# Even 384/384/320 column segments for the conv and mix phases, with the mixed prompt/sample segment split into pieces on the vector engine in conv

A Trainium2 kernel in raw Bass, reviewed for correctness before it was run.

## The reference

~~~python
import jax, jax.numpy as jnp
from jax import lax
import numpy as np
D_MODEL = 1024
BATCH = 1
SEQ = 1024
DEPTH = 1
DEC_BATCH = 8
DEC_SEQ = 8
PAST_LEN = 1024
PAGE_SIZE = 128
HEAD_DIM = 64
HEADS_PER_GROUP = 4
WINDOWS = (128, 512, 2048)
DILATIONS = (1, 4, 16)
N_GROUPS = len(WINDOWS)
N_ATTN_HEADS = N_GROUPS * HEADS_PER_GROUP
ATTN_WIDTH = N_ATTN_HEADS * HEAD_DIM
ATTN_OUT = HEADS_PER_GROUP * HEAD_DIM
ATTN_SCALE = HEAD_DIM ** -0.5
ROPE_THETA = 10000.0
CONV_WIDTH = 768
CONV_K = 3
IN_SPLITS = (ATTN_WIDTH, 2 * ATTN_WIDTH, 3 * ATTN_WIDTH,
             3 * ATTN_WIDTH + CONV_WIDTH, 3 * ATTN_WIDTH + 2 * CONV_WIDTH,
             3 * ATTN_WIDTH + 3 * CONV_WIDTH, 3 * ATTN_WIDTH + 3 * CONV_WIDTH + D_MODEL)
IN_WIDTH = 3 * ATTN_WIDTH + 3 * CONV_WIDTH + 2 * D_MODEL
N_KEYS = 128
N_EXPERTS = N_KEYS * N_KEYS
PEER_HEADS = 8
PEER_TOPK = 16
PEER_KEY_DIM = 256
PEER_BLOCK = 128
NORM_EPS = 1e-6
kernel_name = 'hybrid_dilated_swa_shortconv_peer_step'
def rmsnorm(x, g):
    xf = x.astype(jnp.float32)
    y = xf * lax.rsqrt(jnp.mean(xf * xf, axis=-1, keepdims=True) + NORM_EPS)
    return (y * g.astype(jnp.float32)).astype(x.dtype)
def rope(x, pos):
    half = HEAD_DIM // 2
    inv = ROPE_THETA ** (-jnp.arange(half, dtype=jnp.float32) / half)
    ang = pos.astype(jnp.float32)[:, None] * inv[None, :]
    cos = jnp.cos(ang)[None, :, None, :]
    sin = jnp.sin(ang)[None, :, None, :]
    xf = x.astype(jnp.float32)
    x1, x2 = xf[..., :half], xf[..., half:]
    return jnp.concatenate([x1 * cos - x2 * sin, x2 * cos + x1 * sin], axis=-1).astype(x.dtype)
def dilated_attn_prompt(q, k, v, dil, n_back):
    b, t, h, dh = q.shape
    n = t // dil
    blk = n_back
    nb = -(-n // blk)
    pad = nb * blk - n
    def split(a):
        a = a.reshape(b, n, dil, h, dh).transpose(0, 2, 1, 3, 4)
        a = jnp.pad(a, ((0, 0), (0, 0), (0, pad), (0, 0), (0, 0)))
        return a.reshape(b, dil, nb, blk, h, dh)
    def with_prev(a):
        prev = jnp.pad(a[:, :, :-1], ((0, 0), (0, 0), (1, 0), (0, 0), (0, 0), (0, 0)))
        return jnp.concatenate([prev, a], axis=3)
    qb = split(q)
    kb = with_prev(split(k))
    vb = with_prev(split(v))
    s = jnp.einsum('brnqhd,brnkhd->brnhqk', qb, kb, preferred_element_type=jnp.float32) * ATTN_SCALE
    qi = jnp.arange(blk)[:, None]
    ki = jnp.arange(2 * blk)[None, :]
    dist = qi + blk - ki
    key_row = (jnp.arange(nb)[:, None, None] - 1) * blk + ki[None]
    valid = (dist >= 0)[None] & (dist <= n_back)[None] & (key_row >= 0)
    s = jnp.where(valid[None, None, :, None], s, -jnp.inf)
    m = jnp.max(s, axis=-1, keepdims=True)
    p = jnp.exp(s - m)
    den = jnp.sum(p, axis=-1, keepdims=True)
    o = jnp.einsum('brnhqk,brnkhd->brnqhd', p, vb.astype(jnp.float32)) / jnp.swapaxes(den, 3, 4)
    lse = jnp.swapaxes((m + jnp.log(den))[..., 0], 3, 4)
    o = o.reshape(b, dil, nb * blk, h, dh)[:, :, :n].transpose(0, 2, 1, 3, 4).reshape(b, t, h, dh)
    lse = lse.reshape(b, dil, nb * blk, h)[:, :, :n].transpose(0, 2, 1, 3).reshape(b, t, h)
    return o, lse
def dilated_attn_sample(q, k_new, v_new, cache_kv, dil, n_back, past_len):
    l = cache_kv.shape[1]
    s_len = q.shape[1]
    new_kv = jnp.stack([k_new, v_new], axis=2).astype(cache_kv.dtype)
    full = jnp.concatenate([cache_kv, new_kv], axis=1)
    i = jnp.arange(s_len)[:, None]
    j = jnp.arange(n_back + 1)[None, :]
    back = i - j * dil
    valid = (past_len + back) >= 0
    g = full[:, jnp.clip(l + back, 0, None)]
    s = jnp.einsum('bshd,bskhd->bshk', q, g[:, :, :, 0], preferred_element_type=jnp.float32) * ATTN_SCALE
    s = jnp.where(valid[None, :, None, :], s, -jnp.inf)
    m = jnp.max(s, axis=-1, keepdims=True)
    p = jnp.exp(s - m)
    den = jnp.sum(p, axis=-1, keepdims=True)
    o = jnp.einsum('bshk,bskhd->bshd', p, g[:, :, :, 1].astype(jnp.float32)) / den
    lse = (m + jnp.log(den))[..., 0]
    return o, lse
def token_mix(h, pos, conv_prev, attend, w_in, conv_w, w_attn_o, w_conv_o, w_o):
    bsz, t, _ = h.shape
    z = h @ w_in
    q, k, v, bg, cg, hc, ga, gc = jnp.split(z, IN_SPLITS, axis=-1)
    q = rope(q.reshape(bsz, t, N_ATTN_HEADS, HEAD_DIM), pos)
    k = rope(k.reshape(bsz, t, N_ATTN_HEADS, HEAD_DIM), pos)
    v = v.reshape(bsz, t, N_ATTN_HEADS, HEAD_DIM)
    outs, lses = [], []
    for gi in range(N_GROUPS):
        sl = slice(gi * HEADS_PER_GROUP, (gi + 1) * HEADS_PER_GROUP)
        o, lse = attend(gi, q[:, :, sl], k[:, :, sl], v[:, :, sl])
        outs.append(o)
        lses.append(lse)
    wts = jax.nn.softmax(jnp.stack(lses), axis=0)
    o_attn = jnp.einsum('gbth,gbthd->bthd', wts, jnp.stack(outs)).reshape(bsz, t, ATTN_OUT).astype(h.dtype)
    u = cg * hc
    upad = jnp.concatenate([conv_prev.astype(u.dtype), u], axis=1)
    yc = conv_w[0] * upad[:, 0:t]
    for j in range(1, CONV_K):
        yc = yc + conv_w[j] * upad[:, j:j + t]
    zc = bg * yc
    mix = jax.nn.sigmoid(ga) * (o_attn @ w_attn_o) + jax.nn.sigmoid(gc) * (zc @ w_conv_o)
    return mix @ w_o, k, v, upad[:, t:]
def peer(x, w_query, sub_keys, expert_u, expert_v):
    bsz, t, d = x.shape
    n = bsz * t
    nc = -(-n // PEER_BLOCK)
    xf = jnp.pad(x.reshape(n, d), ((0, nc * PEER_BLOCK - n), (0, 0))).reshape(nc, PEER_BLOCK, d)
    half = PEER_KEY_DIM // 2
    def block(xb):
        q = (xb @ w_query).reshape(PEER_BLOCK, PEER_HEADS, 2, half)
        s1 = jnp.einsum('thd,kd->thk', q[:, :, 0], sub_keys[0], preferred_element_type=jnp.float32)
        s2 = jnp.einsum('thd,kd->thk', q[:, :, 1], sub_keys[1], preferred_element_type=jnp.float32)
        v1, i1 = lax.top_k(s1, PEER_TOPK)
        v2, i2 = lax.top_k(s2, PEER_TOPK)
        cand = (v1[..., :, None] + v2[..., None, :]).reshape(PEER_BLOCK, PEER_HEADS, PEER_TOPK * PEER_TOPK)
        cidx = (i1[..., :, None] * N_KEYS + i2[..., None, :]).reshape(PEER_BLOCK, PEER_HEADS, PEER_TOPK * PEER_TOPK)
        top_s, top_pos = lax.top_k(cand, PEER_TOPK)
        eidx = jnp.take_along_axis(cidx, top_pos, axis=-1)
        gate = jax.nn.softmax(top_s, axis=-1)
        act = jnp.einsum('td,thkd->thk', xb, expert_u[eidx], preferred_element_type=jnp.float32)
        coef = (gate * jax.nn.gelu(act)).astype(xb.dtype)
        return jnp.einsum('thk,thkd->td', coef, expert_v[eidx])
    out = lax.map(block, xf)
    return out.reshape(nc * PEER_BLOCK, d)[:n].reshape(bsz, t, d)
def decoder_layer(x, c, pos, conv_prev, attend, n1, n2, w_ada, b_ada, w_in, conv_w,
                  w_attn_o, w_conv_o, w_o, w_query, sub_keys, expert_u, expert_v):
    mod = jax.nn.silu(c) @ w_ada + b_ada
    sh1, sc1, g1, sh2, sc2, g2 = [m[:, None, :] for m in jnp.split(mod, 6, axis=-1)]
    h = rmsnorm(x, n1) * (1 + sc1) + sh1
    mo, k, v, conv_state = token_mix(h, pos, conv_prev, attend, w_in, conv_w, w_attn_o, w_conv_o, w_o)
    x = x + g1 * mo
    h = rmsnorm(x, n2) * (1 + sc2) + sh2
    x = x + g2 * peer(h, w_query, sub_keys, expert_u, expert_v)
    return x, k, v, conv_state
def setup_inputs(seed: int = 0) -> dict:
    key = jax.random.key(seed)
    ks = iter(jax.random.split(key, 32))
    def nrm(shape, scale):
        return jax.random.normal(next(ks), shape, jnp.float32) * scale
    cache_len = [min(w, PAST_LEN) for w in WINDOWS]
    return {
        'x_prompt': nrm((BATCH, SEQ, D_MODEL), 1.0),
        'x_sample': nrm((DEC_BATCH, DEC_SEQ, D_MODEL), 1.0),
        'cache_kv0': nrm((DEPTH, DEC_BATCH, cache_len[0], 2, HEADS_PER_GROUP, HEAD_DIM), 1.0),
        'cache_kv1': nrm((DEPTH, DEC_BATCH, cache_len[1], 2, HEADS_PER_GROUP, HEAD_DIM), 1.0),
        'cache_kv2': nrm((DEPTH, DEC_BATCH, cache_len[2], 2, HEADS_PER_GROUP, HEAD_DIM), 1.0),
        'state_conv': nrm((DEPTH, DEC_BATCH, CONV_K - 1, CONV_WIDTH), 1.0),
        'c_prompt': nrm((BATCH, D_MODEL), 1.0),
        'c_sample': nrm((DEC_BATCH, D_MODEL), 1.0),
        'norm1_g': 1.0 + nrm((DEPTH, D_MODEL), 0.1),
        'norm2_g': 1.0 + nrm((DEPTH, D_MODEL), 0.1),
        'norm_f_g': 1.0 + nrm((D_MODEL,), 0.1),
        'w_ada': nrm((DEPTH, D_MODEL, 6 * D_MODEL), 0.5 * D_MODEL ** -0.5),
        'b_ada': nrm((DEPTH, 6 * D_MODEL), 0.02),
        'w_in': nrm((DEPTH, D_MODEL, IN_WIDTH), D_MODEL ** -0.5),
        'conv_w': nrm((DEPTH, CONV_K, CONV_WIDTH), CONV_K ** -0.5),
        'w_attn_o': nrm((DEPTH, ATTN_OUT, D_MODEL), ATTN_OUT ** -0.5),
        'w_conv_o': nrm((DEPTH, CONV_WIDTH, D_MODEL), CONV_WIDTH ** -0.5),
        'w_o': nrm((DEPTH, D_MODEL, D_MODEL), D_MODEL ** -0.5),
        'w_query': nrm((DEPTH, D_MODEL, PEER_HEADS * PEER_KEY_DIM), D_MODEL ** -0.5),
        'sub_keys': nrm((DEPTH, 2, N_KEYS, PEER_KEY_DIM // 2), (PEER_KEY_DIM // 2) ** -0.5),
        'expert_u': nrm((DEPTH, N_EXPERTS, D_MODEL), D_MODEL ** -0.5),
        'expert_v': nrm((DEPTH, N_EXPERTS, D_MODEL), PEER_HEADS ** -0.5),
    }
def reference(x_prompt, x_sample, cache_kv0, cache_kv1, cache_kv2, state_conv, c_prompt, c_sample,
              norm1_g, norm2_g, norm_f_g, w_ada, b_ada, w_in, conv_w, w_attn_o, w_conv_o, w_o,
              w_query, sub_keys, expert_u, expert_v):
    caches = (cache_kv0, cache_kv1, cache_kv2)
    t_p = x_prompt.shape[1]
    pos_p = jnp.arange(t_p)
    pos_s = PAST_LEN + jnp.arange(x_sample.shape[1])
    yp, ys = x_prompt, x_sample
    kvp = [[] for _ in range(N_GROUPS)]
    kvs = [[] for _ in range(N_GROUPS)]
    convp, convs = [], []
    for l in range(DEPTH):
        wl = (norm1_g[l], norm2_g[l], w_ada[l], b_ada[l], w_in[l], conv_w[l], w_attn_o[l],
              w_conv_o[l], w_o[l], w_query[l], sub_keys[l], expert_u[l], expert_v[l])
        def attend_p(gi, q, k, v):
            return dilated_attn_prompt(q, k, v, DILATIONS[gi], WINDOWS[gi] // DILATIONS[gi])
        def attend_s(gi, q, k, v, l=l):
            return dilated_attn_sample(q, k, v, caches[gi][l], DILATIONS[gi],
                                       WINDOWS[gi] // DILATIONS[gi], PAST_LEN)
        conv0 = jnp.zeros((yp.shape[0], CONV_K - 1, CONV_WIDTH), yp.dtype)
        yp, kp, vp, cp = decoder_layer(yp, c_prompt, pos_p, conv0, attend_p, *wl)
        ys, ksn, vsn, cs = decoder_layer(ys, c_sample, pos_s, state_conv[l], attend_s, *wl)
        for gi in range(N_GROUPS):
            sl = slice(gi * HEADS_PER_GROUP, (gi + 1) * HEADS_PER_GROUP)
            lp = min(WINDOWS[gi], t_p)
            kvp[gi].append(jnp.stack([kp[:, t_p - lp:, sl], vp[:, t_p - lp:, sl]], axis=2))
            kvs[gi].append(jnp.stack([ksn[:, :, sl], vsn[:, :, sl]], axis=2))
        convp.append(cp)
        convs.append(cs)
    y_prompt = rmsnorm(yp, norm_f_g)
    y_sample = rmsnorm(ys, norm_f_g)
    return (y_prompt, y_sample,
            jnp.stack(kvp[0]), jnp.stack(kvp[1]), jnp.stack(kvp[2]), jnp.stack(convp),
            jnp.stack(kvs[0]), jnp.stack(kvs[1]), jnp.stack(kvs[2]), jnp.stack(convs))
_drawn_inputs = setup_inputs
def setup_inputs(seed=0):
    import zlib
    import numpy as np
    out = dict(_drawn_inputs(seed))
    spreads = {}
    factors = {'cache_kv0': 4.717, 'cache_kv1': 4.689, 'cache_kv2': 6.475, 'norm2_g': 2.784}
    for name, (base, spread) in spreads.items():
        noise = np.random.default_rng([zlib.crc32(name.encode()), seed]).standard_normal(out[name].shape)
        drawn = base * np.exp(spread * noise) if base else spread * noise
        out[name] = __import__('jax').numpy.asarray(drawn.astype(out[name].dtype))
    for name, factor in factors.items():
        out[name] = (out[name] * factor).astype(out[name].dtype)
    return out
~~~

## The kernel before

This version passed the check below.

Parts that the change does not touch are left out, as marked.

~~~python
from contextlib import ExitStack
import concourse.bass as bass
import numpy as np
from concourse import mybir
F32 = mybir.dt.float32
BF16 = mybir.dt.bfloat16
U32 = mybir.dt.uint32
ALU = mybir.AluOpType
ACT = mybir.ActivationFunctionType
AX = mybir.AxisListType.X
P = 128
D = 1024
DC = D // P
SEQ = 1024
NSEQ = 8
NEW = 8
NS = NSEQ * NEW
TOK = SEQ + NS
PT = SEQ // P
NT = PT + 1
PAST = 1024
HD = 64
WINDOWS = (128, 512, 2048)
DILS = (1, 4, 16)
CACHE = tuple(min(w, PAST) for w in WINDOWS)
GROUPS = 3
SLOTS = 4
AW = GROUPS * SLOTS * HD
CW = 768
CT = CW // P
EPS = 1e-6
SCALE = HD ** -0.5
MASKED = -1e30
C_Q, C_K, C_V, C_B = 0, AW, 2 * AW, 3 * AW
C_GA = 3 * AW + 3 * CW
C_GC = C_GA + D
HEADS = 8
KEYS = 128
TOPK = 16
KD = 256
GELU = 2 * (2 / np.pi) ** 0.5
LOW = -3e38
def rows_of(t):
    return P if t < PT else NS
def constants():
    half = HD // 2
    inv = (10000.0 ** (-np.arange(half, dtype=np.float32) / half)).astype(np.float32)
    pos = np.concatenate([np.arange(SEQ), np.tile(PAST + np.arange(NEW), NSEQ)]).astype(np.float32)
# ... lines 49 to 79 left out
    return {
        "rope": rope, "pmask": pmask, "smask": smask, "ident": np.eye(P, dtype=np.float32),
        "iota16": np.tile(np.arange(TOPK, dtype=np.float32), (P, 1)),
    }
BLOCKS = tuple(min(w // P, PT - 1) + 1 for w in WINDOWS)
SBLK = 9
SNEW = SBLK * P
SCOLS = SNEW + GROUPS * NS
def key_blocks(t):
    return [(g, kb) for g in (2, 1, 0) for kb in range(max(0, t - BLOCKS[g] + 1), t + 1)]
NMASK = sum(BLOCKS)
WQKV = 384
QKV_AHEAD = 1
MASK_AT = {2: 0, 1: BLOCKS[2], 0: BLOCKS[2] + BLOCKS[1]}
def mask_block(g, t, kb):
    return MASK_AT[g] + BLOCKS[g] - 1 - (t - kb)
class Names:
# ... lines 97 to 104 left out
    def sb(self, name, shape, dt=F32):
        return self.ctx.enter_context(self.nc.sbuf_tensor(f"{self.name}_{name}", shape, dt))
    def ps(self, name, shape, dt=F32):
        return self.ctx.enter_context(self.nc.psum_tensor(f"{self.name}_{name}", shape, dt))
    def sem(self, name):
        self.spent.append(self.nc.alloc_semaphore(f"{self.name}_{name}"))
# ... lines 111 to 115 left out
ADA_W = 512
ADA_GROUPS = 6 * D // ADA_W
ADA_FIRST = 2 * D // ADA_W
NQ = 1 + NSEQ
# ... lines 120 to 126 left out
def ada(nc, io, keep):
    with ExitStack() as ctx:
        n = Names(nc, ctx, "ada")
        W, NG = ADA_W, ADA_FIRST
# ... lines 131 to 175 left out
        def _(dve):
            dve.wait_ge(exp_done, 1)
            dve.tensor_scalar(e[:], e[:], 1.0, None, ALU.add).then_inc(silu_done, 1)
            dve.wait_ge(silu_done, 1)
            dve.reciprocal(sc[:], e[:]).then_inc(silu_done, 1)
# ... lines 181 to 185 left out
            for g in range(NG):
                dve.wait_ge(mm_done, g + 1)
                dve.tensor_tensor(mod[:, g * W:(g + 1) * W], psM[0:NQ, g % 2, :], mod[:, g * W:(g + 1) * W],
                                  ALU.add).then_inc(added, 1)
            dve.wait_ge(added, NG)
            dve.scalar_tensor_tensor(out=mod[:, D:2 * D], in0=mod[:, D:2 * D], scalar=1.0, in1=gains[:, 0, :],
                                     op0=ALU.add, op1=ALU.mult).then_inc(scaled, 1)
def load_rows(eng, io, dst, t, col, sem):
    if t < PT:
        src = rep_rows(io["mod"], 0, 1, P, 6 * D, col, D)
    else:
        src = rep_rows(io["mod"], 1, NSEQ, NEW, 6 * D, col, D)
    return eng.dma_start(dst[0:rows_of(t), :], src).then_inc(sem, 16)
def load_qkv(eng, io, keep, g, sem):
    w_v = io["w_in"].rearrange("(c p) n -> p c n", p=P)
# ... lines 201 to 208 left out
KC = (DC, CT, DC, 2)
KC_AT = (0, DC, DC + CT, 2 * DC + CT)
# ... lines 211 to 215 left out
def norm(nc, io, keep):
    with ExitStack() as ctx:
        n = Names(nc, ctx, "norm")
        XR = 3
# ... lines 220 to 237 left out
        def _(sp):
            for t in range(NT):
                R = rows_of(t)
# ... lines 241 to 267 left out
        def keep_turned(act, t):
            R = rows_of(t)
# ... lines 270 to 274 left out
        def _(act):
            act.wait_ge(eps_set, 1)
            for t in range(NT):
                R = rows_of(t)
# ... lines 279 to 290 left out
        def _(dve):
            dve.wait_ge(rows_in, 64)
            for t in range(NT):
# ... lines 294 to 302 left out
                dve.tensor_tensor(h[0:R, t % 2, :], m[0:R, t % 2, :], shift[0:R, i, :],
                                  ALU.add).then_inc(shifted, 1)
                if t < PT:
                    at = (G0 + t) * W
                    dve.wait_ge(mm_done, t + 1)
                    dve.tensor_tensor(mod[:, at:at + W], psM[0:NQ, t % 2, :], mod[:, at:at + W],
                                      ALU.add).then_inc(mod_added, 1)
            dve.wait_ge(mod_added, PT)
            dve.scalar_tensor_tensor(out=mod[:, 4 * D:5 * D], in0=mod[:, 4 * D:5 * D], scalar=1.0,
                                     in1=keep["gains"][:, 1, :], op0=ALU.add, op1=ALU.mult).then_inc(mod_scaled, 1)
        @block.tensor
        def _(pe):
            for t in range(NT):
                R = rows_of(t)
# ... lines 317 to 330 left out
def qkv(nc, io, keep):
    with ExitStack() as ctx:
        n = Names(nc, ctx, "qkv")
        W, ROT = WQKV, 4
        HB = W // HD
        NG = 3 * AW // W
        NR = 4 * NT
        slots = [x.rearrange("p (c n) -> p c n", c=DC) for x in keep["w_qkv"]]
        RING = len(slots)
# ... lines 340 to 362 left out
        CACHE_OUT = tuple(min(x, SEQ) for x in WINDOWS)
# ... lines 364 to 386 left out
        def _(pool):
            for i in range(2 * NT, NR):
                g, t = divmod(i, NT)
                R = rows_of(t)
# ... lines 391 to 397 left out
        def _(pe):
            def turn(i):
                g, t = divmod(i, NT)
                R = rows_of(t)
# ... lines 402 to 408 left out
            for i in range(NG * NT):
                g, t = divmod(i, NT)
                R = rows_of(t)
# ... lines 412 to 425 left out
        def _(dve):
            dve.wait_ge(rope_in, 16)
            H = HD // 2
            for i in range(NR):
                g, t = divmod(i, NT)
                R = rows_of(t)
# ... lines 432 to 448 left out
                dve.tensor_tensor(rot[0:R, i % ROT, :], m1[0:R, i % 2, :], m2[0:R, i % 2, :],
                                  ALU.add).then_inc(rot_done, 1)
        @block.scalar
        def _(act):
            for i in range(NR):
                g, t = divmod(i, NT)
                R = rows_of(t)
# ... lines 456 to 461 left out
            for i in range(NR, NG * NT):
                g, t = divmod(i, NT)
                R = rows_of(t)
                at = (g - 4) * W
                dst = V[:, t, at:at + W] if t < PT else Vs[:, at:at + W]
                act.wait_ge(z_done, i + 1)
                act.activation(dst, psZ[0:R, i % 3, 0:W], ACT.Copy).then_inc(v_kept, 1)
def attend(nc, io, keep):
    with ExitStack() as ctx:
        n = Names(nc, ctx, "att")
        NI = PT * SLOTS
        NB = sum(BLOCKS)
        TR = 4
# ... lines 475 to 489 left out
        ACT_B = 2
# ... lines 491 to 509 left out
        def _(pe):
# ... lines 511 to 529 left out
            def outputs(it):
                t, h = divmod(it, SLOTS)
                bl = blocks[it]
                NBT = first[it + 1] - first[it]
# ... lines 534 to 575 left out
        def _(dve):
            def top(it):
                dve.wait_ge(scored, it + 1)
                dve.tensor_reduce(mx[:, it:it + 1], psS[:, 0:len(blocks[it]) * P], AX, ALU.max).then_inc(maxed, 1)
                dve.wait_ge(maxed, it + 1)
                dve.tensor_scalar(nm[:, it:it + 1], mx[:, it:it + 1], -SCALE, None, ALU.mult).then_inc(negated, 1)
            top(0)
            for it in range(NI):
# ... lines 584 to 589 left out
        def _(act):
            def exps(it):
                act.wait_ge(negated, it + 1)
                m = len(blocks[it]) * P
                if it >= 2:
                    act.wait_ge(turned, first[it - 1])
# ... lines 596 to 603 left out
            for it in range(NI):
                carry(act, it, lambda j: j < ACT_B, lambda out, src: act.activation(out, src, ACT.Copy))
                if it + 1 < NI:
                    exps(it + 1)
# ... lines 608 to 617 left out
def sampled(nc, io, keep):
    with ExitStack() as ctx:
        n = Names(nc, ctx, "smp")
        QB = 4
# ... lines 622 to 628 left out
        psS, psT, psO = n.ps("psS", [P, 3 * 512]), n.ps("psT", [P, 3, 512]), n.ps("psO", [P, 2, 512])
        o_rows = n.sb("o_rows", [SLOTS * NEW, QB, 256])
        k_in, v_in, mask_in = n.sems("k_loaded", 2), n.sems("v_loaded", QB), n.sem("mask_loaded")
        q_clear, q_set = n.sem("q_clear"), n.sems("q_set", QB)
# ... lines 633 to 639 left out
        BG = [1] * 4 + [2] * 4 + [0]
# ... lines 641 to 650 left out
        TB = 3
        def place_q(r, copy):
            for b in range(QB):
                for g in range(GROUPS):
                    for h in range(SLOTS):
                        lane, pair = HD * (h % 2), h // 2
                        at = b * 32 + h * NEW
                        tok = (QB * r + b) * NEW
                        copy(qz[lane:lane + HD, g, b, pair, at:at + NEW],
                             qTs[lane:lane + HD, 2 * g + pair, tok:tok + NEW]).then_inc(q_set[b], 1)
        @block.sync
        def _(sp):
            for b in range(NSEQ):
                if b >= 2:
                    sp.wait_ge(k_turned, NB6 * (b - 1))
# ... lines 666 to 683 left out
        KEPT = (NB6 * (QB + 2), NB6 * NSEQ)
        @block.tensor
        def _(pe):
# ... lines 687 to 697 left out
            def scores(b):
# ... lines 699 to 708 left out
                if q == QB - 1:
                    for g in range(GROUPS):
                        for q2 in range(QB):
                            for pair in range(2):
                                last = pe.matmul(psS[:, SNEW + g * NS:SNEW + (g + 1) * NS],
                                                 qz[:, g, q2, pair, :], kTs[:, 2 * g + pair, :],
                                                 start=(q2 == 0 and pair == 0), stop=(q2 == QB - 1 and pair == 1))
                    last.then_inc(scored, 1)
                else:
                    last.then_inc(scored_part, 1)
            def outputs(r):
                pe.wait_ge(normed, r + 1)
                for j in range(TB):
                    if j == 0:
                        pe.wait_ge(k_kept, KEPT[r])
                    for k in range(4 * j, 4 * j + 4):
                        if k < SBLK:
                            last = pe.transpose(psT[:, j, (k % 4) * P:(k % 4 + 1) * P], pr[:, k * P:(k + 1) * P],
                                                ident[:])
                        else:
                            g = k - SBLK
                            last = pe.transpose(psT[0:NS, j, (k % 4) * P:(k % 4 + 1) * P],
                                                pr[:, SNEW + g * NS:SNEW + (g + 1) * NS], ident[:])
                    last.then_inc(p_turned, 1)
                pe.wait_ge(p_kept, (TB + 1) * (r + 1))
                if r:
                    pe.wait_ge(o_kept, 4)
                RW = SLOTS * NEW
                for q in range(QB):
# ... lines 738 to 741 left out
                    for g in range(GROUPS):
                        last = pe.matmul(dst, pT[0:NS, SBLK + g, q * RW:(q + 1) * RW], Vs[:, g * 256:(g + 1) * 256],
                                         start=False, stop=(g == GROUPS - 1))
                    if q % 2:
# ... lines 746 to 752 left out
            turn_keys(0)
            for b in range(NSEQ):
                if b + 1 < NSEQ:
                    turn_keys(b + 1)
                scores(b)
# ... lines 758 to 761 left out
        def _(dve):
            def keep_keys(b):
# ... lines 764 to 767 left out
                for pair in range(2):
                    for j in range(3):
                        i = NB6 * b + 3 * pair + j
                        m = 4 if j < 2 else 1
                        dve.wait_ge(k_turned, i + 1)
                        dve.tensor_copy(kTc[:, b % 2, pair, 4 * j * P:(4 * j + m) * P],
                                        psT[:, i % 3, 0:m * P]).then_inc(k_kept, 1)
            def top(r):
                dve.wait_ge(scored, r + 1)
                dve.wait_ge(mask_in, 16 * (r + 1))
                if r:
                    dve.wait_ge(expd, r)
                dve.tensor_tensor(S[:], psS[:, 0:SCOLS], mask[:], ALU.add).then_inc(masked, 1)
                dve.wait_ge(masked, r + 1)
                dve.tensor_reduce(mx[:, r:r + 1], S[:], AX, ALU.max).then_inc(maxed, 1)
                dve.wait_ge(maxed, r + 1)
                dve.tensor_scalar(nm[:, r:r + 1], mx[:, r:r + 1], -SCALE, None, ALU.mult).then_inc(negated, 1)
            def probs(r):
                dve.wait_ge(expd, r + 1)
                dve.reciprocal(rden[:, r:r + 1], den[:, r:r + 1]).then_inc(inverted, 1)
                dve.wait_ge(inverted, r + 1)
                dve.tensor_scalar(pr[:], pr[:], rden[:, r:r + 1], None, ALU.mult).then_inc(normed, 1)
                for j in range(TB):
                    dve.wait_ge(p_turned, TB * r + j + 1)
                    if j == 0 and r:
                        dve.wait_ge(summed, r)
                    if j < 2:
                        dve.tensor_copy(pT[:, 4 * j:4 * j + 4, :].rearrange("p j c -> p (j c)"),
                                        psT[:, j, :]).then_inc(p_kept, 1)
                    else:
                        dve.tensor_copy(pT[:, 8, :], psT[:, j, 0:P]).then_inc(p_kept, 1)
                        dve.tensor_copy(pT[0:NS, 9:12, :].rearrange("p j c -> p (j c)"),
                                        psT[0:NS, j, P:4 * P]).then_inc(p_kept, 1)
            def keep_o(r):
                dve.wait_ge(summed, r + 1)
                for pair in range(2):
                    for e in range(2):
                        lane, h = HD * e, 2 * pair + e
                        src = psO[lane:lane + HD, 0, 0:QB * 64].rearrange("p (q c) -> p q c", c=64)[
                            :, :, pair * 32 + h * NEW:pair * 32 + (h + 1) * NEW]
                        at = SEQ + QB * r * NEW
                        dst = oT[lane:lane + HD, pair, at:at + QB * NEW].rearrange("p (q i) -> p q i", i=NEW)
                        dve.tensor_copy(dst, src).then_inc(o_kept, 1)
            dve.memset(qz[:], 0.0).then_inc(q_clear, 1)
            for b in range(QB + 1):
                keep_keys(b)
            top(0)
            keep_keys(QB + 1)
            probs(0)
            keep_keys(QB + 2)
            keep_o(0)
            keep_keys(QB + 3)
            top(1)
            probs(1)
            keep_o(1)
        @block.scalar
        def _(act):
            act.wait_ge(q_clear, 1)
            place_q(0, lambda out, src: act.activation(out, src, ACT.Copy))
            for r in range(2):
                act.wait_ge(negated, r + 1)
                if r:
                    act.wait_ge(p_turned, TB * r)
                act.activation(pr[:], S[:], ACT.Exp, bias=nm[:, r:r + 1], scale=SCALE,
                               accum_out=den[:, r:r + 1]).then_inc(expd, 1)
                for i in range(2):
                    act.wait_ge(weighed, 2 * r + i + 1)
                    act.activation(o_rows[:, 2 * i:2 * i + 2, :].rearrange("p q c -> p (q c)"),
                                   psO[0:SLOTS * NEW, i, :], ACT.Copy).then_inc(rows_kept, 1)
SEGS = ((0, 512), (512, 512), (SEQ, NS))
TAIL = 2 + 2 * NSEQ
def conv(nc, io, keep):
    with ExitStack() as ctx:
        n = Names(nc, ctx, "conv")
        NI = CT * 3
        w = keep["w_conv"]
        RS = 2 * NSEQ + 3
        stT = n.sb("stT", [P, CT, RS])
        spare = keep["spare"]
        up = spare[:, 0:2 * (2 + SEQ)].rearrange("p (s c) -> p s c", s=2)
        rest = spare[:, 2 * (2 + SEQ):]
        state = rest[0:RS, 0:CW]
        us = n.sb("us", [P, 2, NSEQ, 2 + NEW])
        cg, y0, y1 = n.sb("cg", [P, 2, 512]), n.sb("y0", [P, 2, 512]), n.sb("y1", [P, 2, 512])
        y2 = y0
        tail = keep["tail"]
        psZ, psT = n.ps("psZ", [P, 2, 3, 512]), n.ps("psT", [P, 1, 512])
        w_in, small_in = n.sems("w_loaded", 2), n.sem("state_loaded")
        st_turned, st_kept, z_done = n.sem("st_turned"), n.sem("st_kept"), n.sem("z")
        c_kept, padded, u_done = n.sem("c_kept"), n.sem("padded"), n.sem("u")
        y_done, gated, tail_set = n.sem("y"), n.sem("gated"), n.sem("tail_set")
        ahead = n.sem("loaded_ahead")
        hT, zT, ident = keep["hT"], keep["zT"], keep["ident"]
        block = ctx.enter_context(nc.Block())
        @block.sync
        def _(sp):
            sp.dma_start(state[0:2 * NSEQ, :], io["state_conv"]).then_inc(small_in, 16)
            sp.dma_start(state[2 * NSEQ:RS, :], io["conv_w"]).then_inc(small_in, 16)
            for j in range(2, CT):
                sp.wait_ge(z_done, 3 * (j - 1))
                load_conv(sp, io, keep, j, w_in[j % 2])
            for j in range(2):
                load_mix(sp, io, keep, j, ahead)
            sp.wait_ge(ahead, 128)
        @block.tensor
        def _(pe):
            for i in range(NI):
                j, s = divmod(i, 3)
                a, m = SEGS[s]
                if i == 1:
                    pe.wait_ge(small_in, 32)
                    for c in range(CT):
                        last = pe.transpose(psT[:, 0, c * RS:(c + 1) * RS], state[:, c * P:(c + 1) * P],
                                            ident[0:RS, 0:RS])
                    last.then_inc(st_turned, 1)
                if s == 0 and j >= 2:
                    pe.wait_ge(w_in[j % 2], 48 * (j // 2))
                if i >= 2:
                    pe.wait_ge(gated, i - 1)
                for part in (1, 2, 0):
                    for k in range(DC):
                        last = pe.matmul(psZ[:, i % 2, part, 0:m], w[:, j % 2, k, part, :], hT[:, k, a:a + m],
                                         start=(k == 0), stop=(k == DC - 1))
                last.then_inc(z_done, 1)
        @block.scalar
        def _(act):
            act.wait_ge(st_turned, 1)
            act.activation(stT[:].rearrange("p j c -> p (j c)"), psT[:, 0, 0:CT * RS], ACT.Copy).then_inc(st_kept, 1)
            for i in range(NI):
                j, s = divmod(i, 3)
                m = SEGS[s][1]
                act.wait_ge(z_done, i + 1)
                if i >= 2:
                    act.wait_ge(u_done, i - 1)
                act.activation(cg[:, i % 2, 0:m], psZ[:, i % 2, 1, 0:m], ACT.Copy).then_inc(c_kept, 1)
        @block.vector
        def _(dve):
            for s in range(2):
                dve.memset(up[:, s, 0:2], 0.0).then_inc(padded, 1)
            dve.wait_ge(padded, 2)
            dve.wait_ge(st_kept, 1)
            for i in range(NI):
                j, s = divmod(i, 3)
                a, m = SEGS[s]
                if s < 2:
                    U = lambda d: up[:, j % 2, 2 + a - d:2 + a - d + m]
                    shape = lambda ap: ap
                else:
                    U = lambda d: us[:, j % 2, :, 2 - d:2 - d + NEW]
                    shape = lambda ap: ap.rearrange("p (b i) -> p b i", i=NEW)
                    dve.tensor_copy(us[:, j % 2, :, 0:2], stT[:, j, 0:2 * NSEQ].rearrange("p (b k) -> p b k", k=2)
                                    ).then_inc(padded, 1)
                dve.wait_ge(c_kept, i + 1)
                dve.tensor_tensor(U(0), shape(cg[:, i % 2, 0:m]), shape(psZ[:, i % 2, 2, 0:m]),
                                  ALU.mult).then_inc(u_done, 1)
                dve.wait_ge(u_done, i + 1)
                dve.wait_ge(padded, 2 + j + (s == 2))
                if i >= 2:
                    dve.wait_ge(gated, i - 1)
                dve.tensor_scalar(shape(y0[:, i % 2, 0:m]), U(2), stT[:, j, 2 * NSEQ:2 * NSEQ + 1], None,
                                  ALU.mult).then_inc(y_done, 1)
                dve.wait_ge(y_done, 3 * i + 1)
                dve.scalar_tensor_tensor(out=shape(y1[:, i % 2, 0:m]), in0=U(1), scalar=stT[:, j, 2 * NSEQ + 1:2 * NSEQ + 2],
                                         in1=shape(y0[:, i % 2, 0:m]), op0=ALU.mult, op1=ALU.add).then_inc(y_done, 1)
                dve.wait_ge(y_done, 3 * i + 2)
                dve.scalar_tensor_tensor(out=shape(y2[:, i % 2, 0:m]), in0=U(0), scalar=stT[:, j, 2 * NSEQ + 2:2 * NSEQ + 3],
                                         in1=shape(y1[:, i % 2, 0:m]), op0=ALU.mult, op1=ALU.add).then_inc(y_done, 1)
                dve.wait_ge(y_done, 3 * i + 3)
                dve.tensor_tensor(zT[:, j, a:a + m], y2[:, i % 2, 0:m], psZ[:, i % 2, 0, 0:m],
                                  ALU.mult).then_inc(gated, 1)
                if s == 1:
                    dve.tensor_copy(tail[:, j, 0:2], up[:, j % 2, SEQ:SEQ + 2]).then_inc(tail_set, 1)
                if s == 2:
                    dve.tensor_copy(tail[:, j, 2:TAIL].rearrange("p (b k) -> p b k", k=2),
                                    us[:, j % 2, :, NEW:NEW + 2]).then_inc(tail_set, 1)
def mix(nc, io, keep):
    with ExitStack() as ctx:
        n = Names(nc, ctx, "mix")
        NI = DC * 3
        AT, w = KC_AT, keep["w_mix"]
        sg, br = n.sb("sg", [P, 2, 2, 512]), n.sb("br", [P, 2, 2, 512])
        psZ = n.ps("psZ", [P, 2, 4, 512])
        w_in = n.sems("w_loaded", 2)
        z_done, gates, weighed, mixed = n.sem("z"), n.sem("gates"), n.sem("weighed"), n.sem("mixed")
        hT, zT, oT, mT = keep["hT"], keep["zT"], keep["oT"], keep["mT"]
        ahead = n.sem("loaded_ahead")
        block = ctx.enter_context(nc.Block())
        @block.sync
        def _(sp):
            wo_v = io["w_o"].rearrange("(c p) n -> p c n", p=P)
            for j in range(2, DC):
                sp.wait_ge(z_done, 3 * (j - 1))
                load_mix(sp, io, keep, j, w_in[j % 2])
            sp.dma_start(keep["w_out"], wo_v).then_inc(ahead, 16)
            sp.wait_ge(ahead, 16)
        @block.tensor
        def _(pe):
            for i in range(NI):
                j, s = divmod(i, 3)
                a, m = SEGS[s]
                if s == 0 and j >= 2:
                    pe.wait_ge(w_in[j % 2], 64 * (j // 2))
                if i >= 2:
                    pe.wait_ge(weighed, 2 * (i - 1))
                for q, src in enumerate((hT, zT, hT, oT)):
                    for k in range(KC[q]):
                        last = pe.matmul(psZ[:, i % 2, q, 0:m], w[:, j % 2, AT[q] + k, :], src[:, k, a:a + m],
                                         start=(k == 0), stop=(k == KC[q] - 1))
                last.then_inc(z_done, 1)
        @block.scalar
        def _(act):
            for i in range(NI):
                m = SEGS[i % 3][1]
                act.wait_ge(z_done, i + 1)
                if i >= 2:
                    act.wait_ge(weighed, 2 * (i - 1))
                for q in range(2):
                    act.activation(sg[:, i % 2, q, 0:m], psZ[:, i % 2, 2 * q, 0:m], ACT.Sigmoid).then_inc(gates, 1)
        @block.vector
        def _(dve):
            for i in range(NI):
                j, s = divmod(i, 3)
                a, m = SEGS[s]
                dve.wait_ge(gates, 2 * (i + 1))
                if i >= 2:
                    dve.wait_ge(mixed, i - 1)
                for q in range(2):
                    dve.tensor_tensor(br[:, i % 2, q, 0:m], sg[:, i % 2, q, 0:m], psZ[:, i % 2, 2 * q + 1, 0:m],
                                      ALU.mult).then_inc(weighed, 1)
                dve.wait_ge(weighed, 2 * (i + 1))
                dve.tensor_tensor(mT[:, j, a:a + m], br[:, i % 2, 0, 0:m], br[:, i % 2, 1, 0:m],
                                  ALU.add).then_inc(mixed, 1)
def out(nc, io, keep):
    with ExitStack() as ctx:
# ... lines 1002 to 1004 left out
        psM, psT = n.ps("psM", [P, 2, D]), n.ps("psT", [P, 2, 512])
        tail, tailT = keep["tail"], n.sb("tailT", [TAIL, CW])
        t_turned, t_kept, t_stored = n.sem("t_turned"), n.sem("t_kept"), n.sem("t_stored")
        x_in, rows_in, ahead = n.sems("x_loaded", 2), n.sem("rows_loaded"), n.sem("loaded_ahead")
        projected, gated, added, stored = n.sem("projected"), n.sem("gated"), n.sem("added"), n.sems("stored", 2)
        mT = keep["mT"]
        wq_v = io["w_query"].rearrange("(c p) n -> p c n", p=P)
        block = ctx.enter_context(nc.Block())
        @block.sync
        def _(sp):
            for i, t in enumerate((0, PT)):
                load_rows(sp, io, gate[:, i, :], t, 2 * D, rows_in)
            for t in range(NT):
                R = rows_of(t)
                if t >= 2:
                    sp.wait_ge(added, t - 1)
                src = io["x_prompt"][t * P:t * P + R, :] if t < PT else io["x_sample"]
                sp.dma_start(x[0:R, t % 2, :], src).then_inc(x_in[t % 2], 16)
                if 1 <= t <= 2:
                    sp.dma_start(keep["wq"][:, :, (t - 1) * D:t * D], wq_v[:, :, (t - 1) * D:t * D]).then_inc(ahead, 16)
            sp.wait_ge(t_kept, 2)
            sp.dma_start(io["conv_prompt"], tailT[0:2, :]).then_inc(t_stored, 16)
            sp.dma_start(io["conv_sample"], tailT[2:TAIL, :]).then_inc(t_stored, 16)
            sp.wait_ge(t_stored, 32)
            sp.wait_ge(ahead, 32)
        @block.scalar
        def _(act):
            act.wait_ge(t_turned, 1)
            act.activation(tailT[:, 0:512], psT[0:TAIL, 0, :], ACT.Copy).then_inc(t_kept, 1)
            act.activation(tailT[:, 512:CW], psT[0:TAIL, 1, 0:CW - 512], ACT.Copy).then_inc(t_kept, 1)
        @block.gpsimd
        def _(pool):
            for t in range(NT):
                R = rows_of(t)
# ... lines 1039 to 1043 left out
        def _(pe):
            for t in range(NT):
                R = rows_of(t)
                if t >= 2:
                    pe.wait_ge(gated, t - 1)
                for i in range(2):
                    for k in range(DC):
# ... lines 1051 to 1053 left out
                if t == 0:
                    for j in range(CT):
                        last = pe.transpose(psT[0:TAIL, j // 4, (j % 4) * P:(j % 4 + 1) * P], tail[:, j, :],
                                            keep["ident"][:])
                    last.then_inc(t_turned, 1)
        @block.vector
        def _(dve):
            dve.wait_ge(rows_in, 32)
            for t in range(NT):
                R = rows_of(t)
# ... lines 1064 to 1066 left out
                dve.tensor_tensor(y[0:R, t % 2, :], psM[0:R, t % 2, :], gate[0:R, t // PT, :],
                                  ALU.mult).then_inc(gated, 1)
                dve.wait_ge(gated, t + 1)
                dve.wait_ge(x_in[t % 2], 16 * (t // 2 + 1))
                if t >= 2:
                    dve.wait_ge(stored[t % 2], 16 * (t // 2))
                dve.tensor_tensor(x1[0:R, t % 2, :], y[0:R, t % 2, :], x[0:R, t % 2, :], ALU.add).then_inc(added, 1)
def wait_apart(eng, sem, value, passed):
    eng.wait_ge(sem, value)
# ... lines 1076 to 1089 left out
def peer(nc, io, keep):
    with ExitStack() as ctx:
# ... lines 1092 to 1094 left out
        LAST = NT * HEADS
# ... lines 1096 to 1132 left out
        gelu_in, gelu_exp = n.sem("gelu_in"), n.sem("gelu_exp")
        x2_done, f_squared, f_rooted, y_done = n.sem("x2"), n.sem("f_squared"), n.sem("f_rooted"), n.sem("y_done")
        own, folded = n.sem("own"), n.sem("folded")
        ident = keep["ident"]
        block = ctx.enter_context(nc.Block())
        def x1_rows(t, R):
            return io["x1"][bass.ds(t * P, R), :]
        def is_sample(t):
            return isinstance(t, int) and t == PT
        def experts_of(t):
            return TOPK // 2 if is_sample(t) else TOPK
        def experts_before(t, kind):
            if isinstance(t, int) and t == 0 and kind == 0:
                return 0
            return TOPK // 2 if is_sample(t) and kind else TOPK
        def experts_next(t):
            if isinstance(t, int) and t >= PT - 1:
                return TOPK // 2 if t == PT - 1 else 0
            return TOPK
        def experts_of_job(t, kind, ahead):
            return experts_next(t) if kind + ahead >= HEADS else experts_of(t)
        def before(s, E, of=1):
            return TOPK // of * s if E == TOPK else TOPK // 2 // of * (s + PT * HEADS)
        def landed(s, E, slot):
            return 2 * s + slot + 1 if E == TOPK else s + PT * HEADS + 1
        def walk(eng, step):
            def tile(t):
# ... lines 1160 to 1172 left out
        def _(sp):
            twice = bass.AP(io["x1"].tensor, io["x1"].offset + SEQ * D, [[0, 2], [D, NS], [1, D]])
            def tile(t, R, after=None):
                if after:
                    sp.wait_ge(scaled, t + 1)
                    sp.dma_start(xp[:], x1_rows(t + 1, P) if after == P else twice).then_inc(xp_in, 16)
                if not isinstance(t, int) or t:
                    sp.wait_ge(y_done, t)
                    sp.dma_start(io["y_prompt"][bass.ds((t - 1) * P, P), :], y[:]).then_inc(stored, 16)
                sp.dma_start(xf[0:R, :], x1_rows(t, R)).then_inc(xf_in, 16)
# ... lines 1183 to 1196 left out
            tile(PT - 1, P, NS)
            sp.wait_ge(y_done, PT)
            load_rows(sp, io, gate2, PT, 5 * D, gate_in)
            tile(PT, NS)
            sp.wait_ge(y_done, NT)
            sp.dma_start(io["y_sample"], y[0:NS, :]).then_inc(stored, 16)
            sp.wait_ge(stored, 16 * NT)
        @block.gpsimd
        def _(pool):
            pool.memset(eps, EPS).then_inc(eps_set, 1)
            passed = pool_passed
            def gather(table, idx, k, dst, loaded):
                pool.indirect_dma_start(
                    out=dst, out_offset=None, in_=table,
                    in_offset=bass.IndirectOffsetOnAxis(ap=idx[:, k:k + 1], axis=0)).then_inc(loaded, 16)
            def step(s, b, EU, EV):
                for i in range(TOPK // 4):
# ... lines 1214 to 1240 left out
        def _(pe):
# ... lines 1242 to 1275 left out
            def step(t, kind, h, b):
                s = t * HEADS + h
                EV = experts_before(t, kind)
# ... lines 1279 to 1295 left out
            ES = experts_of(PT)
# ... lines 1297 to 1305 left out
        def _(act):
# ... lines 1307 to 1342 left out
            def step(t, kind, h, b):
                s = t * HEADS + h
                E = experts_of(t)
# ... lines 1346 to 1368 left out
        def _(dve):
            link = Link(dve, own)
            def prep(t):
                dve.wait_ge(row_in, 96 if is_sample(t) else 32)
                dve.wait_ge(rooted, t + 1)
                link(dve.reciprocal(rs, rt))
# ... lines 1375 to 1377 left out
                dve.wait_ge(scaled, t + 1)
                dve.tensor_tensor(h2n[:], m[:], shift[:], ALU.add).then_inc(shifted, 1)
            def experts(j, b, E):
                def halves(f):
# ... lines 1382 to 1402 left out
                link.wait()
                dve.tensor_scalar(nbest[:, :], best[:, 0:1], -1.0, None, ALU.mult).then_inc(best_neg, 1)
                link(dve.max_index(pos[:, 8:16], best[:, 8:16], c2))
                link.wait()
# ... lines 1407 to 1435 left out
            def final(t, R):
                added = before(HEADS * (t + 1), experts_of(t), 2)
                dve.wait_ge(v_even_free, V2 + added)
                dve.wait_ge(v_odd_free, V2 + added)
                dve.tensor_tensor(acc[:], acc[:], psA[:], ALU.add).then_inc(acc_read, 1)
                total = acc
                if is_sample(t):
                    dve.wait_ge(folded, 1)
                    total = psA
                else:
                    dve.wait_ge(acc_read, t + 1)
                dve.wait_ge(gate_in, 32 if R == P else 48)
                link(dve.tensor_tensor(m[0:R, :], total[0:R, :], gate2[0:R, :], ALU.mult))
                link.wait()
                dve.wait_ge(xf_in, 16 * (t + 1))
                dve.tensor_tensor(x2[0:R, :], m[0:R, :], xf[0:R, :], ALU.add).then_inc(x2_done, 1)
                dve.wait_ge(f_rooted, t + 1)
                link(dve.reciprocal(rsf[0:R, :], rtf[0:R, :]))
# ... lines 1454 to 1456 left out
                dve.scalar_tensor_tensor(out=y[0:R, :], in0=x2[0:R, :], scalar=rsf[0:R, :], in1=gainf[0:R, :],
                                         op0=ALU.mult, op1=ALU.mult).then_inc(y_done, 1)
            def dot(s, k, E):
                dve.wait_ge(u_in[k % U], 16 * landed(s, E, k // U))
                dve.tensor_tensor_reduce(rows_u[:, k % U, :], rows_u[:, k % U, :], h2[:, :], 1.0, 0.0,
                                         ALU.mult, ALU.add, act_[:, k:k + 1]).then_inc(u_free, 1)
            def add_row(s, i, E, b, first):
                if i == 0:
# ... lines 1465 to 1472 left out
                dve.scalar_tensor_tensor(out=acc[:, :], in0=rows_v[:, 0, i % V2, :], scalar=c,
                                         in1=acc[:, :], op0=ALU.mult, op1=ALU.add).then_inc(v_even_free, 1)
            def coefs(s, E, EB, b):
                a = act_[:, 0:E]
# ... lines 1477 to 1482 left out
                link.wait()
                dve.tensor_scalar(g3[:, 0:E], g1[:, 0:E], -50.0, None, ALU.max).then_inc(gelu_in, 1)
                dve.wait_ge(gelu_exp, s + 1)
                link(dve.tensor_scalar(g1[:, 0:E], g4[:, 0:E], 1.0, None, ALU.add))
# ... lines 1487 to 1526 left out
            ES = experts_of(PT)
# ... lines 1528 to 1530 left out
def layer(nc, io):
    with ExitStack() as whole:
# ... lines 1533 to 1546 left out
        with ExitStack() as front:
            ring = Names(nc, front, "front").sb("ring", [P, DC * D])
            SLOT = DC * WQKV
# ... lines 1550 to 1580 left out
def kernel(x_prompt, x_sample, cache_kv0, cache_kv1, cache_kv2, state_conv, c_prompt, c_sample, norm1_g, norm2_g,
# ... lines 1582 to 1596 left out
    io = {k: nc.dram_tensor(f"in_{k}", v.shape, F32, kind="ExternalInput").ap() for k, v in a.items()}
    io["cache"] = [io[f"cache{g}"] for g in range(GROUPS)]
    outs = []
    def output(shape):
        outs.append(f"out_{len(outs)}")
        return nc.dram_tensor(outs[-1], shape, F32, kind="ExternalOutput").ap()
# ... lines 1603 to 1607 left out
    io["mod"] = nc.dram_tensor("mod_rows", (1 + NSEQ, 6 * D), F32, kind="Internal").ap()
    io["x1"] = nc.dram_tensor("x_after_mixing", (TOK, D), F32, kind="Internal").ap()
# ... lines 1610 to 1615 left out
~~~

## The change

The 1088 token columns were cut into 512, 512 and a 64-column sample segment, so one matmul stream in three was very short. The change cuts them into 384, 384 and 320, so that every segment gives the tensor engine a long stream. In `conv` the last segment holds 256 prompt columns and all 64 sample columns. The vector engine therefore handles it as two pieces, each with its own history source, and the semaphores it increments count pieces instead of segments.

~~~diff
--- before.py
+++ after.py
@@ -833,9 +833,9 @@
                 for i in range(2):
                     act.wait_ge(weighed, 2 * r + i + 1)
                     act.activation(o_rows[:, 2 * i:2 * i + 2, :].rearrange("p q c -> p (q c)"),
                                    psO[0:SLOTS * NEW, i, :], ACT.Copy).then_inc(rows_kept, 1)
-SEGS = ((0, 512), (512, 512), (SEQ, NS))
+SEGS = ((0, 3 * P), (3 * P, 3 * P), (6 * P, TOK - 6 * P))
 TAIL = 2 + 2 * NSEQ
 def conv(nc, io, keep):
     with ExitStack() as ctx:
         n = Names(nc, ctx, "conv")
@@ -857,8 +857,13 @@
         c_kept, padded, u_done = n.sem("c_kept"), n.sem("padded"), n.sem("u")
         y_done, gated, tail_set = n.sem("y"), n.sem("gated"), n.sem("tail_set")
         ahead = n.sem("loaded_ahead")
         hT, zT, ident = keep["hT"], keep["zT"], keep["ident"]
+        def pieces(s):
+            a, m = SEGS[s]
+            return [(a, m, 0)] if a + m <= SEQ else [(a, SEQ - a, 0), (SEQ, NS, SEQ - a)]
+        def pieces_before(i):
+            return (len(SEGS) + 1) * (i // 3) + i % 3
         block = ctx.enter_context(nc.Block())
         @block.sync
         def _(sp):
             sp.dma_start(state[0:2 * NSEQ, :], io["state_conv"]).then_inc(small_in, 16)
@@ -882,9 +887,9 @@
                     last.then_inc(st_turned, 1)
                 if s == 0 and j >= 2:
                     pe.wait_ge(w_in[j % 2], 48 * (j // 2))
                 if i >= 2:
-                    pe.wait_ge(gated, i - 1)
+                    pe.wait_ge(gated, pieces_before(i - 1))
                 for part in (1, 2, 0):
                     for k in range(DC):
                         last = pe.matmul(psZ[:, i % 2, part, 0:m], w[:, j % 2, k, part, :], hT[:, k, a:a + m],
                                          start=(k == 0), stop=(k == DC - 1))
@@ -897,9 +902,9 @@
                 j, s = divmod(i, 3)
                 m = SEGS[s][1]
                 act.wait_ge(z_done, i + 1)
                 if i >= 2:
-                    act.wait_ge(u_done, i - 1)
+                    act.wait_ge(u_done, pieces_before(i - 1))
                 act.activation(cg[:, i % 2, 0:m], psZ[:, i % 2, 1, 0:m], ACT.Copy).then_inc(c_kept, 1)
         @block.vector
         def _(dve):
             for s in range(2):
@@ -907,40 +912,46 @@
             dve.wait_ge(padded, 2)
             dve.wait_ge(st_kept, 1)
             for i in range(NI):
                 j, s = divmod(i, 3)
-                a, m = SEGS[s]
-                if s < 2:
-                    U = lambda d: up[:, j % 2, 2 + a - d:2 + a - d + m]
-                    shape = lambda ap: ap
-                else:
-                    U = lambda d: us[:, j % 2, :, 2 - d:2 - d + NEW]
-                    shape = lambda ap: ap.rearrange("p (b i) -> p b i", i=NEW)
-                    dve.tensor_copy(us[:, j % 2, :, 0:2], stT[:, j, 0:2 * NSEQ].rearrange("p (b k) -> p b k", k=2)
-                                    ).then_inc(padded, 1)
-                dve.wait_ge(c_kept, i + 1)
-                dve.tensor_tensor(U(0), shape(cg[:, i % 2, 0:m]), shape(psZ[:, i % 2, 2, 0:m]),
-                                  ALU.mult).then_inc(u_done, 1)
-                dve.wait_ge(u_done, i + 1)
-                dve.wait_ge(padded, 2 + j + (s == 2))
-                if i >= 2:
-                    dve.wait_ge(gated, i - 1)
-                dve.tensor_scalar(shape(y0[:, i % 2, 0:m]), U(2), stT[:, j, 2 * NSEQ:2 * NSEQ + 1], None,
-                                  ALU.mult).then_inc(y_done, 1)
-                dve.wait_ge(y_done, 3 * i + 1)
-                dve.scalar_tensor_tensor(out=shape(y1[:, i % 2, 0:m]), in0=U(1), scalar=stT[:, j, 2 * NSEQ + 1:2 * NSEQ + 2],
-                                         in1=shape(y0[:, i % 2, 0:m]), op0=ALU.mult, op1=ALU.add).then_inc(y_done, 1)
-                dve.wait_ge(y_done, 3 * i + 2)
-                dve.scalar_tensor_tensor(out=shape(y2[:, i % 2, 0:m]), in0=U(0), scalar=stT[:, j, 2 * NSEQ + 2:2 * NSEQ + 3],
-                                         in1=shape(y1[:, i % 2, 0:m]), op0=ALU.mult, op1=ALU.add).then_inc(y_done, 1)
-                dve.wait_ge(y_done, 3 * i + 3)
-                dve.tensor_tensor(zT[:, j, a:a + m], y2[:, i % 2, 0:m], psZ[:, i % 2, 0, 0:m],
-                                  ALU.mult).then_inc(gated, 1)
-                if s == 1:
-                    dve.tensor_copy(tail[:, j, 0:2], up[:, j % 2, SEQ:SEQ + 2]).then_inc(tail_set, 1)
-                if s == 2:
-                    dve.tensor_copy(tail[:, j, 2:TAIL].rearrange("p (b k) -> p b k", k=2),
-                                    us[:, j % 2, :, NEW:NEW + 2]).then_inc(tail_set, 1)
+                for p, (a, m, off) in enumerate(pieces(s)):
+                    q = pieces_before(i) + p
+                    if a < SEQ:
+                        U = lambda d: up[:, j % 2, 2 + a - d:2 + a - d + m]
+                        shape = lambda ap: ap
+                    else:
+                        U = lambda d: us[:, j % 2, :, 2 - d:2 - d + NEW]
+                        shape = lambda ap: ap.rearrange("p (b i) -> p b i", i=NEW)
+                        dve.tensor_copy(us[:, j % 2, :, 0:2], stT[:, j, 0:2 * NSEQ].rearrange(
+                            "p (b k) -> p b k", k=2)).then_inc(padded, 1)
+                    cols = slice(off, off + m)
+                    dve.wait_ge(c_kept, i + 1)
+                    dve.tensor_tensor(U(0), shape(cg[:, i % 2, cols]), shape(psZ[:, i % 2, 2, cols]),
+                                      ALU.mult).then_inc(u_done, 1)
+                    dve.wait_ge(u_done, q + 1)
+                    dve.wait_ge(padded, 2 + j + (a >= SEQ))
+                    if i >= 2:
+                        dve.wait_ge(gated, pieces_before(i - 1))
+                    dve.tensor_scalar(shape(y0[:, i % 2, cols]), U(2), stT[:, j, 2 * NSEQ:2 * NSEQ + 1], None,
+                                      ALU.mult).then_inc(y_done, 1)
+                    dve.wait_ge(y_done, 3 * q + 1)
+                    dve.scalar_tensor_tensor(out=shape(y1[:, i % 2, cols]), in0=U(1),
+                                             scalar=stT[:, j, 2 * NSEQ + 1:2 * NSEQ + 2],
+                                             in1=shape(y0[:, i % 2, cols]), op0=ALU.mult,
+                                             op1=ALU.add).then_inc(y_done, 1)
+                    dve.wait_ge(y_done, 3 * q + 2)
+                    dve.scalar_tensor_tensor(out=shape(y2[:, i % 2, cols]), in0=U(0),
+                                             scalar=stT[:, j, 2 * NSEQ + 2:2 * NSEQ + 3],
+                                             in1=shape(y1[:, i % 2, cols]), op0=ALU.mult,
+                                             op1=ALU.add).then_inc(y_done, 1)
+                    dve.wait_ge(y_done, 3 * q + 3)
+                    dve.tensor_tensor(zT[:, j, a:a + m], y2[:, i % 2, cols], psZ[:, i % 2, 0, cols],
+                                      ALU.mult).then_inc(gated, 1)
+                    if a + m == SEQ:
+                        dve.tensor_copy(tail[:, j, 0:2], up[:, j % 2, SEQ:SEQ + 2]).then_inc(tail_set, 1)
+                    if a >= SEQ:
+                        dve.tensor_copy(tail[:, j, 2:TAIL].rearrange("p (b k) -> p b k", k=2),
+                                        us[:, j % 2, :, NEW:NEW + 2]).then_inc(tail_set, 1)
 def mix(nc, io, keep):
     with ExitStack() as ctx:
         n = Names(nc, ctx, "mix")
         NI = DC * 3
~~~

## The check

The check is the build for the chip, then a run in the instruction-level simulator with its race detector on. The run must end, and the outputs must be finite and agree with the reference within bounds. The ways it can end:

A. it passes
B. a data race: two accesses to the same memory (SBUF, PSUM or DRAM) that nothing orders, a PSUM bank conflict among them
C. a semaphore race: a wait that different increments can meet, or an increment or clear that is not ordered with a wait and can change what the wait sees
D. deadlock or hang: instructions wait on each other for ever, whether the build finds the cycle, the simulator stops, or the run times out
E. NaN or inf turns up in an output or on the way
F. wrong values: finite, but they differ from the reference by more than the check allows
G. a read of memory that was never written or still holds another tile's data, or an access out of bounds
H. the build refuses the kernel: no space, an operand or instruction that the hardware rules do not allow, or a check of the builder such as low-precision accumulation
I. the chip stops the program with an error

## The review, before the run

**Segments and pieces.** `SEGS` becomes (0,384), (384,384), (768,320), since `TOK` is 1088.
- `pieces(0)` and `pieces(1)` return one entry each, because 384 and 768 do not pass `SEQ`.
- `pieces(2)` returns (768,256,0) and (1024,64,256). Together they cover columns 0 to 1088 once, so every column of `zT` is written before `mix` reads it.
- `cols` is 0:256 and 256:320, inside the 320 columns that the matmuls and the ACT copy produce.

**Counting (the place that deserves the least trust).** Each `j` now gives four pieces. `pieces_before(i)` is 4·(i//3) + i%3: 0, 1, 2, then 4, 5, 6, then 8. The two-piece segment comes last in each `j`, so the formula is exact.
- For i=3 and i=4, `pieces_before(i - 1)` is 2 and 4. These are exactly the pieces of segments 0..1 and 0..2, so both halves of segment 2 are included before its slot is reused.

**PSUM `psZ`.** PE refills slot i%2 after `pe.wait_ge(gated, pieces_before(i - 1))`, which covers all pieces of segment i-2. `gated` follows `u_done` and `c_kept`, so the ACT read of part 1 and the DVE reads of parts 2 and 0 are finished. Each part has its own 512-word bank, and ACT and DVE read different parts. Each group starts with `start=(k == 0)`, so old accumulation bits do not matter.

**`cg`.** ACT overwrites slot i%2 after `u_done` reaches `pieces_before(i - 1)`, which includes the sample piece's read at 256:320.

**`y0`/`y1`/`y2`.** The DVE wait on `gated` covers segment i-2. Within segment 2, piece 1's wait on `gated` does not count piece 0's gate, but piece 0 uses columns 0:256 and piece 1 uses 256:320 of the slot, so they do not overlap. `y_done` rises by three per piece, and the waits 3q+1, 3q+2, 3q+3 use the global piece index q. The `u_done` wait is q+1.

**`padded`.** There are two memsets plus one `us` copy per `j`. The prompt pieces wait for 2+j, already reached. The sample piece waits for 2+j+1, after its own copy. No wait exceeds its increments.

**History.** At a=384 and a=768, `U(2)` begins two columns into the previous segment's output in `up`. That output was completed behind an earlier `u_done` wait. The columns at 0:2 come from the memset. The sample piece reads `us`, so the prompt does not leak across the seam at 1024.

**Tails.** `a + m == SEQ` holds only for (768,256), after `up[..., 1024:1026]` is written. `a >= SEQ` holds only for the sample piece. Each fires once per `j` and they write disjoint columns of `tail`. The next writes to the same `up` and `us` slots come two `j` later on the same engine, as before.

**Weights.** The sync engine still waits `3 * (j - 1)` on `z_done`, and PE still increments it once per segment with three segments per `j`. This is unchanged and right.

**`mix`.** It is purely columnwise: `hT`, `zT`, `oT` and `mT` are indexed by one token axis that already held samples at `SEQ` onwards. A slice 768:1088 is ordinary. Its counts are per segment and unchanged, and m is at most 384 in 512-wide buffers and banks.

**Python details.** The lambdas are called within the iteration that defines them. The loop names `p` and `q` hide nothing used later in that function.

**Shapes.** Sample views are 64 columns rearranged as 8×8, and the `us` slices are also 8×8. The Trainium skill's PSUM page limits a matmul output to 512 fp32 columns in one bank, and 384 satisfies it.

**Numerics.** The reduction order per column is the same, so values should not move.

The remaining doubt is a use of `SEGS` in lines not shown; nothing visible outside `conv` and `mix` refers to it.

Chances: A 94%, B 2%, C 0.5%, D 0.5%, E 0.5%, F 1.5%, G 0.5%, H 0.4%, I 0.1%.

Forecast: A

## The result

The version passed the check.

## Which parts matter

Each of these was run through the same check:

- the change without its part at lines 886 to 886 (from `pe.wait_ge(gated, i - 1)`) of the kernel before: failed with a data race ("PsumBankConflict: PSUM bank conflict (core 0): PE WRITE(conv_psZ) and the earlier DVE READ(conv_psZ) both use PSUM bank 2, partitions 0-31, and nothing orders them: the earlier instruction is DVE instruction #412 and engine PE is only synchronized with DVE instructions through #409. Two engines may not access one 2048-byte PSUM bank within the same 32-partition quadrant at the same time, reads included and whether or not their bytes overlap (here partitions 0-127 on DVE and 0-127 on PE): the bank is one single-ported RAM per partition and the hardware do")
- the change without its part at lines 901 to 901 (from `act.wait_ge(u_done, i - 1)`) of the kernel before: passed the check
- the change without its part at lines 911 to 942 (from `a, m = SEGS[s]`) of the kernel before: was refused by the build ("AssertionError: tensor_tensor free size mismatch: AP[0] has 64 elements per partition, AP[1] has 320 elements per partition /   line 1615, in kernel: layer(nc, io) /   line 1582, in layer: conv(nc, io, keep)")

## Why

**PE against DVE on `psZ`.** PE refills slot i%2 after `pe.wait_ge(gated, pieces_before(i - 1))`. The DVE now increments `gated` once per piece, four times per `j`, while `i` still counts three segments per `j`.

At i=3 the old and the new value are both 2. At i=4 the old value is 3 and the new one is 4, because segment 2 has a prompt piece and a sample piece. A wait for 3 is met when the prompt piece is gated, while the sample piece still has to read columns 256:320 of the same slot.

The first part-run decides this. With the old `gated, i - 1` it failed with a PSUM bank conflict between a PE write and a DVE read of `conv_psZ`. The message says PE was synchronized only through DVE instruction #409 and met a read by #412. That gap of three fits the step from the prompt piece's gate to the `tail` copy, the `us` copy and then the sample piece's multiply, if waits are not numbered. The message itself names no trip.

**ACT against DVE on `cg`.** The second part-run kept the old `act.wait_ge(u_done, i - 1)` and passed, although at i=4 its value of 3 does not cover the sample piece's read of `cg`. The reason lies two lines earlier: `act.wait_ge(z_done, i + 1)`. PE produces that `z_done` only after waiting for `gated` to reach `pieces_before(i - 1)`. By then each of those pieces has already gone through `dve.wait_ge(u_done, q + 1)` on the DVE.

So the corrected PE wait orders the `cg` reuse transitively, and the new ACT value is consistent but not needed. The same chain runs on through `c_kept` to the DVE and appears to cover the reuse of `y0` and `y1`. A version without the corrected DVE wait on `gated` was not run.

**The vector body.** The third part-run kept the old DVE body with the new `SEGS`. The build refused it: 64 elements per partition against 320. The old `else` branch pairs the 64-column `us` view with all 320 columns of segment 2. `pieces(2)` gives (768, 256, 0) and (1024, 64, 256), and `cols` picks the matching part of `cg`, `psZ` and `y0`/`y1`.

**Counts inside the DVE.** With `q = pieces_before(i) + p`, the waits `u_done, q + 1` and `y_done, 3 * q + 1` to `3 * q + 3` track one and three increments per piece. The formula is exact because the two-piece segment is the last of each `j`. With the double piece first, it would be too low for the later segments of the same `j` (not run). `padded` still rises once per `j`, and within that `j` only the sample piece waits for that increment.

**Tails and history.** `a + m == SEQ` selects the piece that ends at column 1024. Keeping `s == 1` would have copied `up[:, j % 2, SEQ:SEQ + 2]` after a segment that ends at column 768, before those columns held this `j`'s values (not run). The sample piece takes its history from `us`, so prompt columns do not cross the seam.

**`mix`.** It works column by column over one token axis and counts per segment, so its lines need no change. At most 384 columns fit its 512-wide slots.

**Not settled.** Every part-run kept the new `SEGS`. The `padded` wait, the `tail` conditions and `mix` were not tested alone, and nothing shown measures speed.

## On a chip

No chip run is shown. The Trainium skill's PSUM page says that two engines on one bank and quadrant raise an error rather than stall. By the code, the `gated` wait keeps PE out of the banks DVE still reads, whatever the engine speeds, while the gain in time from longer segments is left open.

## The review in hindsight

The forecast was right. The deciding step was the count over trips: it gave `pieces_before` as 0, 1, 2, 4, 5, 6, 8. It noted that the wait for i=4 is 4, so that "both halves of segment 2 are included before its slot is reused". It also called this counting the place of least trust, and the first part-run shows that the old value there is a real PSUM conflict.

One explanation was right but could have gone further. For `cg` the review wrote "ACT overwrites slot i%2 after `u_done` reaches `pieces_before(i - 1)`, which includes the sample piece's read". That is true, but the part-run with the old ACT value also passed. The wait on `z_done` just above already brings in PE's wait on `gated`. Following that chain would have shown which of the changed waits carries the ordering and which only repeats it.

## What to carry to other kernels

When one loop trip starts to increment a semaphore more than once, list every wait on that semaphore and recompute its value in the new unit with real trip numbers. A value that is too low does not make that wait hang; it can let the producer in early, as the PSUM conflict in the first part-run shows. Then trace the chain of waits across engines: one stale wait may be covered by another, as the ACT wait was here, and that cover lasts only while the other wait is right.
